# A change to a kernel

A Trainium2 kernel in raw Bass. Each change is traced through the code before it is run; then its result is given, and at the end why.

## The inputs

From the reference program:

~~~python
D_MODEL = 2048
BATCH = 1
SEQ = 512
DEPTH = 1
GRID_W = 64
CTX_LEN = 256
HEAD_DIM = 64
A_WIDTH = D_MODEL // 4
B_WIDTH = 3 * D_MODEL // 8
C_WIDTH = D_MODEL - A_WIDTH - B_WIDTH
MIX_WIDTH = A_WIDTH + B_WIDTH + C_WIDTH
A_GROUPS = A_WIDTH // HEAD_DIM
B_HEADS = B_WIDTH // HEAD_DIM
C_HEADS = C_WIDTH // HEAD_DIM
CHUNK = 128
DECAY_LORA = 64
ICLR_LORA = 64
GATE_LORA = 128
B_COLS = 3 * B_WIDTH + 2 * DECAY_LORA + 2 * ICLR_LORA + GATE_LORA
IN_COLS = 2 * A_WIDTH + B_COLS + 3 * C_WIDTH
WIN_ROWS = 8
WIN_COLS = 16
D_FF = 4 * D_MODEL
N_MOD = 6
ALPHA = (2 * DEPTH) ** 0.25
BETA = (8 * DEPTH) ** -0.25
ATTN_SCALE = HEAD_DIM ** -0.5
LN_EPS = 1e-5
GN_EPS = 64e-5
NEG_INF = -1e30
kernel_name = "hybrid_gmlp_rwkv7_natten_dit_block"
_drawn_inputs = setup_inputs
def setup_inputs(seed: int = 0) -> dict:
    key = jax.random.key(seed)
    ks = jax.random.split(key, 32)
    f32 = jnp.float32
    def nrm(i, shape, scale):
        return jax.random.normal(ks[i], shape, f32) * scale
    L = DEPTH
    taps = jnp.array([0.25, 0.5, 0.25], f32)[None, :, None]
    return {
        "x": nrm(0, (BATCH, SEQ, D_MODEL), 1.0),
        "c": nrm(1, (BATCH, D_MODEL), 1.0),
        "ctx": nrm(2, (BATCH, CTX_LEN, D_MODEL), 1.0),
        "c_ctx": nrm(3, (D_MODEL,), 1.0),
        "ada_w": nrm(4, (L, D_MODEL, N_MOD * D_MODEL), 0.5 * D_MODEL ** -0.5),
        "ada_b": nrm(5, (L, N_MOD * D_MODEL), 0.01),
        "w_in": nrm(6, (L, D_MODEL, IN_COLS), D_MODEL ** -0.5),
        "gm_ws": nrm(7, (L, A_GROUPS, CHUNK, CHUNK), CHUNK ** -0.5),
        "gm_bs": 1.0 + nrm(8, (L, A_GROUPS, CHUNK), 0.1),
        "rw_shift": taps + nrm(9, (L, 3, B_COLS), 0.05),
        "rw_w0": jax.random.uniform(ks[10], (L, 2, B_WIDTH), f32, -4.0, 1.0),
        "rw_w2": nrm(11, (L, 2, DECAY_LORA, B_WIDTH), DECAY_LORA ** -0.5),
        "rw_a0": nrm(12, (L, 2, B_WIDTH), 0.5),
        "rw_a2": nrm(13, (L, 2, ICLR_LORA, B_WIDTH), ICLR_LORA ** -0.5),
        "rw_g2": nrm(14, (L, GATE_LORA, B_WIDTH), GATE_LORA ** -0.5),
        "rw_kk": 0.85 + nrm(15, (L, B_WIDTH), 0.1),
        "rw_ka": 1.0 + nrm(16, (L, B_WIDTH), 0.1),
        "rw_rk": nrm(17, (L, B_HEADS, HEAD_DIM), 0.1),
        "rw_gn_g": 1.0 + nrm(18, (L, B_WIDTH), 0.1),
        "rw_gn_b": nrm(19, (L, B_WIDTH), 0.02),
        "na_rpb": nrm(20, (L, C_HEADS, 2 * WIN_ROWS - 1, 2 * WIN_COLS - 1), 0.1),
        "w_out": nrm(21, (L, MIX_WIDTH, D_MODEL), BETA * MIX_WIDTH ** -0.5),
        "ln1_g": 1.0 + nrm(22, (L, D_MODEL), 0.1),
        "ln1_b": nrm(23, (L, D_MODEL), 0.02),
        "w_up": nrm(24, (L, D_MODEL, D_FF), D_MODEL ** -0.5),
        "w_down": nrm(25, (L, D_FF, D_MODEL), BETA * D_FF ** -0.5),
        "ln2_g": 1.0 + nrm(26, (L, D_MODEL), 0.1),
        "ln2_b": nrm(27, (L, D_MODEL), 0.02),
    }
def setup_inputs(seed=0):
    import zlib
    import numpy as np
    out = dict(_drawn_inputs(seed))
    spreads = {}
    factors = {'ctx': 5.146,
     'c_ctx': 2.988,
     'ada_b': 6.391,
     'gm_bs': 8.0,
     'rw_w2': 7.764,
     'rw_a0': 5.632,
     'rw_a2': 4.008,
     'rw_kk': 18.363,
     'rw_ka': 6.3,
     'rw_rk': 3.594,
     'rw_gn_g': 8.0,
     'rw_gn_b': 64.0,
     'na_rpb': 64.0,
     'ln1_b': 2.867,
     'ln2_b': 2.841}
    for name, (base, spread) in spreads.items():
        noise = np.random.default_rng([zlib.crc32(name.encode()), seed]).standard_normal(out[name].shape)
        drawn = base * np.exp(spread * noise) if base else spread * noise
        out[name] = jnp.asarray(drawn.astype(out[name].dtype))
    for name, factor in factors.items():
        out[name] = (out[name] * factor).astype(out[name].dtype)
    return out
~~~

## The kernel

This version passes the check below. Parts that the changes do not touch are left out, as marked.

~~~python
from contextlib import ExitStack
import numpy as np
import concourse.bass as bass
from concourse import mybir
F32 = mybir.dt.float32
F32R = mybir.dt.float32r
U32 = mybir.dt.uint32
ALU = mybir.AluOpType
ACT = mybir.ActivationFunctionType
AX = mybir.AxisListType
P = 128
D = 2048
KT = D // P
SEQ, CTX = 512, 256
TOK = CTX + SEQ
NCH = TOK // P
CCH = CTX // P
HD = 64
APAIRS, BPAIRS, CPAIRS = 4, 6, 6
DFF = 8192
TILE = KT * P
HALF = TILE // 2
ADA_TILES = 6 * KT
RING0, RING1, RING2 = 7, 3, 4
SPLIT2 = 2
FIRST_ADA = 35
CTX_TILES = 2 + 2 * BPAIRS + 2 * CPAIRS
PAD_ADA = FIRST_ADA + 5 * (CTX_TILES // 2)
N0 = PAD_ADA + CTX_TILES
N1 = 2 * (3 + 3 * BPAIRS + 3 * CPAIRS + 2 * APAIRS)
EFF = 8
FT = DFF // EFF // P
N2 = 2 * KT + EFF * 4 * FT
ALPHA = 2.0 ** 0.25
CDEC = float(np.exp(-0.5)) / 2
GRID_W, ROWS, QC, WC = 64, 8, 16, 32
WIN0 = [0, 8, 24, 32]
NPAR = 18
LEVELS = [2, 4, 8, 16, 32, 64]
NG = NCH * 2 // 4
ZW = TOK + 4
Z_CTX, Z_LAT = 1, CTX + 3
SMALL_BOTH, SMALL_FIRST, SMALL_B = 2 * P, 32 + PAD_ADA + 9 + P, 512 + 14 * P + BPAIRS * NPAR
ORDER = [[0, 1, 2, 3, 4, 5], [1, 0, 5, 4, 3, 2]]
PRIME2 = 4
GROUP_B, GROUP_C = 1, 1 + BPAIRS
B_PER = dict(lw=16, done=1, dir=2, gm0=2, sq=1, ss=1, ssmax=2, norm=1, kkn=1, convk=1, convv=1,
# ... lines 48 to 50 left out
C_PER = dict(bias=16, cp=1, vwp=1, vwe=1, smm=8, sadd=8, max=8, exp=8, pn=8, tp=8, tpe=8, pv=8, done=1, vch=9)
A_PER = dict(gv=4, gu=4, tp=4, tpe=4, var=1, std=1, ln=4, mix=4, done=4, vch=0)
E_PER = dict(x=16, ln=32, ln2row=32, mixraw=16, mixh=16, mixl=16, gcb=32, gmm=32, grow=32, omm=6, oev=8, och=16, var=8, std=8,
             ln1=4, htp=16, hev=16, hch=16, hsplit=16, urelu=8, usq=8, uch=16, dmm=12, dev=16, qch=16, vch=0, fin=4, stored=64)
class Turn:
    def __init__(self, eng, j, tick, chain=None, per=0):
        self.eng, self.j, self.tick, self.chain, self.per, self.n = eng, j, tick, chain, per, 0
    def wait(self, sem, per, n):
        if isinstance(self.j, int):
            self.eng.wait_ge(sem, self.j * per + n)
        else:
            self.eng.wait_ge(sem, self.j * per + n)
            self.eng.sem_inc(self.tick, 1)
    def step(self, ins):
        self.n += 1
        ins.then_inc(self.chain, 1)
        self.wait(self.chain, self.per, self.n)
def build_block(nc, stream0, stream1, stream2, xT, ctxT, xtok, small, bias, lnrows, loraw, out):
    with ExitStack() as es:
        sem = lambda n: es.enter_context(nc.semaphore(n))
        banks = [es.enter_context(nc.psum_tensor(f"bank{i}", [P, 512], F32)) for i in range(8)]
        mixd = nc.dram_tensor("mixer_outputs", (KT, P, SEQ), F32, kind="Internal").ap()
        zctxd = nc.dram_tensor("context_projections", (CTX_TILES + 2, P, CTX), F32, kind="Internal").ap()
        n_alloc = [0]
        def take(n, dt=F32, scope=es):
            n_alloc[0] += 1
            return scope.enter_context(nc.sbuf_tensor(f"buf{n_alloc[0]}", [P, n], dt))[:, :]
        small_s = take(SMALL_BOTH)
        ident = small_s[:, 0:P]
        ones_head = small_s[:, P:2 * P]
        mod = take(PAD_ADA * 2)
        modv = mod[:, 0:2 * ADA_TILES].rearrange("p (c k s) -> p c k s", c=6, s=2)
        scl1 = take(2 * KT).rearrange("p (k s) -> p k s", s=2)
        scl2 = take(KT)
        eps_ln, eps_gn, zero = take(1), take(1), take(1)
# ... lines 86 to 89 left out
        wl = [f1(HALF, F32R) for _ in range(RING1)]
        xh, xl = (f1(KT * SEQ, F32R).rearrange("p (k t) -> p k t", k=KT) for _ in range(2))
        small2 = f1(SMALL_FIRST)
        cin, adab_s, lp = small2[:, 0:32], small2[:, 32:32 + PAD_ADA], small2[:, 32 + PAD_ADA:41 + PAD_ADA]
        ones_row = small2[:, 41 + PAD_ADA:]
        phase = ExitStack()
        f0 = lambda n, dt=F32: take(n, dt, phase)
        ring0 = [f0(TILE) for _ in range(RING0)]
        ring0k = [r.rearrange("p (k n) -> p k n", k=KT) for r in ring0]
        cm = f0(KT * CTX).rearrange("p (k t) -> p k t", k=KT)
        xraw = f0(8 * SEQ).rearrange("p (k t) -> p k t", k=8)
        csil = f0(KT * 2).rearrange("p (k s) -> p k s", k=KT)
        cth = f0(KT * 2)
        zst = [f0(CTX), f0(CTX)]
        phase.close()
        zpad = [f1(ZW), f1(ZW), f1(SEQ + 2)]
        mst = f1(SEQ)
        phase = ExitStack()
        f0 = lambda n, dt=F32: take(n, dt, phase)
# ... lines 109 to 116 left out
        AH, RH, BH, KH = f0(TOK), f0(SEQ), f0(TOK), f0(TOK)
        GVS, ZS, WT = AH, BH, KH
        AT, BT, KTT, VT = (f0(TOK) for _ in range(4))
        LT = f0(12 * P)
        RB = f0(8 * P)
        GT, RK = f0(4 * P), f0(4 * P)
        units = lambda a: a.rearrange("p (i h n) -> p i h n", h=2, n=P)
        NK = GT[:, 0:NCH * HD]
        Y = f0(SEQ)
        MB = [f0(P), f0(P)]
        US, MQ = RK[:, 0:P], RK[:, P:P + HD]
        smid, sdif, e1, e2, pp = (f0(NCH) for _ in range(5))
        X, XT, TT = f0(12 * P), f0(12 * P), f0(12 * P)
# ... lines 130 to 134 left out
        f0 = lambda n, dt=F32: take(n, dt, phase)
# ... lines 136 to 139 left out
        S = [f0(512) for _ in range(2)]
        PR = [f0(512) for _ in range(2)]
        PT = [f0(512).rearrange("p (c q) -> p c q", c=4) for _ in range(2)]
# ... lines 143 to 168 left out
        second.close()
        tick = sem("sequencer_ticks")
        loaded0 = [sem(f"tile_slot_{b}_loaded") for b in range(RING0)]
        used0 = sem("whole_tiles_used")
        rawld = [sem(f"raw_slot_{b}_loaded") for b in range(RING1)]
        high, split, used1 = sem("pieces_high_part"), sem("pieces_split"), sem("pieces_used")
        rawld2 = [sem(f"raw2_slot_{b}_loaded") for b in range(RING2)]
        high2, split2, used2 = sem("pieces2_high_part"), sem("pieces2_split"), sem("pieces2_used")
        setup, setc, setxr = sem("small_inputs_loaded"), sem("context_loaded"), sem("latents_loaded")
        v_setup, a_setup = sem("vector_setup_steps"), sem("scalar_setup_steps")
        mod_ev, v_mod = sem("modulation_copied"), sem("modulation_scales_ready")
        xmod, xhigh, xsplit = sem("latents_modulated"), sem("latents_high_part"), sem("latents_split")
        cm_ready, zst_ev = sem("context_modulated"), sem("context_products_copied")
# ... lines 182 to 187 left out
        B = {n: sem("b_" + n) for n in B_PER}
        C = {n: sem("c_" + n) for n in C_PER}
        A = {n: sem("a_" + n) for n in A_PER}
        E = {n: sem("e_" + n) for n in E_PER}
        Q = banks[2:]
        PA, PB = banks[0], banks[1]
        lat = slice(CTX, TOK)
        def tokc(i):
            return slice(P * i, P * i + P)
        block = es.enter_context(nc.Block())
        @block.sync
        def _(sp):
            sp.dma_start(small_s, small["both"]).then_inc(setup, 16)
            sp.dma_start(small2, small["first"]).then_inc(setup, 16)
            for b in range(RING0):
                sp.dma_start(ring0[b], stream0[b]).then_inc(loaded0[b], 16)
            sp.dma_start(cm, ctxT).then_inc(setc, 16)
            with sp.Fori(1, N0 // RING0) as s:
                for b in range(RING0):
                    sp.wait_ge(used0, s * RING0 + (b - RING0 + 1))
                    sp.dma_start(ring0[b][:, None, :], stream0[bass.ds(s * RING0 + b, 1)].rearrange("o p n -> p o n")
                                 ).then_inc(loaded0[b], 16)
            for b in range(RING1):
                sp.dma_start(raw[b], stream1[b]).then_inc(rawld[b], 16)
            with sp.Fori(1, N1 // RING1) as s:
                for b in range(RING1):
                    sp.wait_ge(split, s * RING1 + (b - RING1 + 1))
                    sp.dma_start(raw[b][:, None, :], stream1[bass.ds(s * RING1 + b, 1)].rearrange("o p n -> p o n")
                                 ).then_inc(rawld[b], 16)
            for b in range(N1 % RING1):
                sp.wait_ge(split, N1 // RING1 * RING1 + b - RING1 + 1)
                sp.dma_start(raw[b], stream1[N1 // RING1 * RING1 + b]).then_inc(rawld[b], 16)
            sp.wait_ge(A["done"], APAIRS)
            sp.wait_ge(used1, N1)
            sp.wait_ge(mst_out, 16 * (1 + BPAIRS + CPAIRS))
            sp.wait_ge(mix_out, 16 * APAIRS)
            for b in range(RING2):
                sp.dma_start(raw2[b], stream2[b]).then_inc(rawld2[b], 16)
            sp.dma_start(mixraw, mixd.rearrange("k p t -> p k t")).then_inc(E["mixraw"], 16)
            sp.dma_start(xr, xtok).then_inc(E["x"], 16)
            sp.dma_start(lng, lnrows[0:1, :].to_broadcast([P, D])).then_inc(E["ln"], 16)
            sp.dma_start(lnb, lnrows[1:2, :].to_broadcast([P, D])).then_inc(E["ln"], 16)
            with sp.Fori(1, N2 // RING2) as s:
                for b in range(RING2):
                    sp.wait_ge(split2, s * RING2 + (b - RING2 + 1))
                    sp.dma_start(raw2[b][:, None, :], stream2[bass.ds(s * RING2 + b, 1)].rearrange("o p n -> p o n")
                                 ).then_inc(rawld2[b], 16)
            for m in range(4):
                sp.wait_ge(E["fin"], m + 1)
                sp.dma_start(out[m], xr[:, m, :]).then_inc(E["stored"], 16)
            sp.wait_ge(E["stored"], 64)
        @block.gpsimd
        def _(pool):
            G = nc.gpsimd
            for n in range(2):
                if n:
                    pool.wait_ge(xsplit, 1)
                pool.dma_start(xraw, xT[:, 8 * n:8 * n + 8, :]).then_inc(setxr, 16)
                pool.wait_ge(setxr, 16 * (n + 1))
                pool.wait_ge(v_mod, 2)
                for k in range(8):
                    g = G.tensor_scalar(xraw[:, k, :], xraw[:, k, :], scl1[:, 8 * n + k, 0:1], modv[:, 0, 8 * n + k, 0:1],
                                        ALU.mult, ALU.add)
                g.then_inc(xmod, 1)
                pool.wait_ge(xmod, n + 1)
                G.tensor_copy(xh[:, 8 * n:8 * n + 8, :], xraw).then_inc(xhigh, 1)
                pool.wait_ge(xhigh, n + 1)
                G.tensor_tensor(xl[:, 8 * n:8 * n + 8, :], xraw, xh[:, 8 * n:8 * n + 8, :].bitcast(F32), ALU.subtract
                                ).then_inc(xsplit, 1)
            def split_piece(wait, n, b):
                wait(rawld[b], 16, n, True)
                G.tensor_copy(wh[b], raw[b]).then_inc(high, 1)
                wait(high, RING1, n, False)
                G.tensor_tensor(wl[b], raw[b], wh[b].bitcast(F32), ALU.subtract).then_inc(split, 1)
            def fixed(s_, per, n, slot):
                pool.wait_ge(s_, 16 * (n // RING1 + 1) if slot else n + 1)
            for b in range(RING1):
                split_piece(fixed, b, b)
            with pool.Fori(1, N1 // RING1) as s:
                t = Turn(pool, s, tick)
                for b in range(RING1):
                    t.wait(used1, RING1, b + 1 - RING1)
                    split_piece(lambda s_, per, n, slot: t.wait(s_, per, 16 if slot else n + 1), b, b)
            for b in range(N1 % RING1):
                n = N1 // RING1 * RING1 + b
                pool.wait_ge(used1, n + 1 - RING1)
                split_piece(fixed, n, b)
            with pool.Fori(0, N2 // RING2) as s:
                t = Turn(pool, s, tick)
                for b in range(RING2):
                    t.wait(high2, RING2, b + 1)
                    G.tensor_tensor(wl2[b % SPLIT2], raw2[b], wh2[b % SPLIT2].bitcast(F32), ALU.subtract).then_inc(split2, 1)
            pool.wait_ge(E["ln1"], 4)
            pool.dma_start(lng, lnrows[2:3, :].to_broadcast([P, D])).then_inc(E["ln2row"], 16)
            pool.dma_start(lnb, lnrows[3:4, :].to_broadcast([P, D])).then_inc(E["ln2row"], 16)
        class Projection:
            def __init__(self, t, group, tiles_=3, first_tile=0):
                self.t, self.group, self.n, self.tiles, self.first = t, group, 0, tiles_, first_tile
# ... lines 286 to 304 left out
            def rest(self):
                self.parts(8 * self.tiles - self.n)
# ... lines 307 to 372 left out
                def tmul(x):
                    l, g = divmod(x, NG)
                    if x >= 2:
                        w("tev", 18 * d + x - 1)
                    if l:
                        w("dev", 18 * d + x - NG + 1)
                    for u in range(4):
                        us = slice(P * (4 * g + u), P * (4 * g + u) + P)
                        mm = pe.matmul(Q[x % 2][:, P * u:P * u + P], LT[:, us], X[:, us], start=True, stop=True)
                    mm.then_inc(B["tmm"], 1)
                def dmul(x):
                    l, g = divmod(x, NG)
                    w("tev", 18 * d + x + 1)
                    if x >= 2:
                        w("dev", 18 * d + x - 1)
                    for u in range(4):
                        us = slice(P * (4 * g + u), P * (4 * g + u) + P)
                        if l < 5:
                            pe.matmul(Q[2 + x % 2][:, P * u:P * u + P], XT[:, us], TT[:, us], start=True, stop=True)
                        mm = pe.matmul(Q[4 + x % 2][:, P * u:P * u + P], TT[:, us], XT[:, us], start=True, stop=True)
                    mm.then_inc(B["dmm"], 1)
# ... lines 394 to 457 left out
            def scores(x):
                b, h = divmod(x, 2)
                hs = slice(64 * h, 64 * h + 64)
                if x >= 2:
                    w("sadd", x - 1)
                qt = qs[hs, P * b:P * b + P]
                pe.matmul(Q[x % 2][:, 0:256], qt, kv[hs, :, WIN0[b]:WIN0[b] + WC], start=True, stop=True)
                pe.matmul(Q[x % 2][:, 256:512], qt, ks[hs, 0:CTX], start=True, stop=True).then_inc(C["smm"], 1)
            def turn(x):
                w("pn", x + 1)
                if x >= 2:
                    w("tpe", x - 1)
                for c in range(4):
                    mm = pe.transpose(Q[2 + x % 2][:, P * c:P * c + P], PR[x % 2][:, P * c:P * c + P], ident)
                mm.then_inc(C["tp"], 1)
            def values(x):
                b, h = divmod(x, 2)
                w("tpe", x + 1)
                for c in range(4):
                    src = vw[:, 2 * b + c if c < 2 else 6 + c, 64 * h:64 * h + 64]
                    mm = pe.matmul(Q[4][64 * h:64 * h + 64, P * b:P * b + P], src, PT[x % 2][:, c, :],
                                   start=c == 0, stop=c == 3)
                mm.then_inc(C["pv"], 1)
# ... lines 481 to 493 left out
            def turn(j):
                pe.wait_ge(A["gv"], j + 1)
                for n in range(4):
                    mm = pe.transpose(Q[j][:, P * n:P * n + P], gv[j][:, P * n:P * n + P], ident)
                mm.then_inc(A["tp"], 1)
# ... lines 499 to 517 left out
        def triple(pe, bank, lh, ll, rh, rl, start, stop):
            pe.matmul(bank[:, :], lh, rh, start=start, stop=False)
            pe.matmul(bank[:, :], lh, rl, start=False, stop=False)
            return pe.matmul(bank[:, :], ll, rh, start=False, stop=stop)
        def pe_second_half(pe):
            def gate_row(c):
                for k in range(KT):
                    pe.wait_ge(E["gcb"], KT * c + k + 1)
                    if k >= 2:
                        pe.wait_ge(E["grow"], KT * c + k - 1)
                    pe.matmul(banks[k % 2][:, 0:P], gcb[k % 2], ident, start=True, stop=True).then_inc(E["gmm"], 1)
# ... lines 529 to 586 left out
        def _(pe):
            pe.wait_ge(setup, 32)
            pe.wait_ge(a_setup, 2)
            def ada_tile(t, b, bank, col, first_loop):
                t.wait(loaded0[b], 16, 16 if first_loop else 16 * (FIRST_ADA // RING0) + 16)
                for k in range(KT):
                    mm = pe.matmul(banks[bank][:, 2 * col:2 * col + 2], ring0k[b][:, k, :], csil[:, k, :],
                                   start=k == 0, stop=k == KT - 1)
                mm.then_inc(used0, 1)
            with pe.Fori(0, FIRST_ADA // RING0) as s:
                t = Turn(pe, s, tick)
                for b in range(RING0):
                    if b in (0, 4):
                        t.wait(mod_ev, 2, 1 + b // 4)
                    ada_tile(t, b, b // 4, b % 4, True)
            pe.wait_ge(cm_ready, 1)
            with pe.Fori(0, CTX_TILES // 2) as s:
                t = Turn(pe, s, tick)
                for b in range(RING0):
                    if b in (0, 3):
                        t.wait(loaded0[b], 16, 16 * (FIRST_ADA // RING0) + 16)
                        t.wait(zst_ev, 2, b // 3 + 1)
                        for k in range(KT):
                            mm = pe.matmul(banks[2 + b // 3][:, 0:CTX], ring0k[b][:, k, :], cm[:, k, :],
                                           start=k == 0, stop=k == KT - 1)
                        mm.then_inc(used0, 1)
                        continue
                    if b in (1, 4):
                        t.wait(mod_ev, 2, 2 * (FIRST_ADA // RING0) + 1 + b // 4)
                    ada_tile(t, b, b // 4, b - 1 if b < 3 else b - 4, False)
            pe.wait_ge(xsplit, 2)
            pe.wait_ge(mod_ev, 2 + 2 * (FIRST_ADA // RING0) + CTX_TILES)
            Projection(Turn(pe, 0, tick), 0).rest()
            Projection(Turn(pe, 0, tick), 1).rest()
            pe.wait_ge(lora_ready, 2)
            with pe.Fori(0, BPAIRS) as j:
                pe_rwkv(Turn(pe, j, tick))
            with pe.Fori(0, CPAIRS) as j:
                pe_attention(Turn(pe, j, tick))
            pe_gmlp(pe)
            pe_second_half(pe)
        def act_take_tile(t, group, q, psum=None):
            if q < 2:
                t.eng.dma_start(zpad[q][:, None, Z_CTX:Z_CTX + CTX],
                                zctxd[bass.ds(2 * (t.j + group) + q, 1)].rearrange("o p n -> p o n")).then_inc(z_ctx, 16)
            act_take_latents(t, group, q)
        def act_take_latents(t, group, q):
            t.wait(used1, 6, 6 * group + 2 * q + 2)
            dst = zpad[q][:, Z_LAT:Z_LAT + SEQ] if q < 2 else zpad[2][:, 1:1 + SEQ]
            nc.scalar.copy(dst, (PA, PB)[q % 2][:, :]).then_inc(z_ev, 1)
        def act_store_mix(t, sems, tile):
            t.wait(sems["done"], 1, 2)
            t.eng.dma_start(mixd[bass.ds(t.j + tile, 1)].rearrange("o p n -> p o n"), mst[:, None, :]).then_inc(mst_out, 16)
        def act_rwkv(t):
            act = t.eng
            w = lambda n, k: t.wait(B[n], B_PER[n], k)
            act.dma_start(lw[:, None, :], loraw[bass.ds(t.j, 1)].rearrange("o p n -> p o n")).then_inc(B["lw"], 16)
            w("convk", 1)
            nc.scalar.activation(t1, cK, ACT.Square, scale=pc[:, 13:14]).then_inc(B["sq"], 1)
# ... lines 646 to 726 left out
            def expo(x):
                w("max", x + 1)
                if x >= 2:
                    w("tp", x - 1)
                nc.scalar.activation(PR[x % 2], S[x % 2], ACT.Exp, bias=negmax[:, x:x + 1],
                                     accum_out=esum[:, x:x + 1]).then_inc(C["exp"], 1)
            def turned(x):
                w("tp", x + 1)
                if x >= 2:
                    w("pv", x - 1)
                nc.scalar.copy(PT[x % 2].rearrange("p c q -> p (c q)"), Q[2 + x % 2][:, :]).then_inc(C["tpe"], 1)
# ... lines 738 to 770 left out
        def act_second_half(act):
            act.wait_ge(A["done"], APAIRS)
            def high_part(t, pos, per, base):
                t.wait(rawld2[pos % RING2], 16 * per // RING2, 16 * ((base + pos) // RING2) + 16)
                if base + pos >= SPLIT2:
                    t.wait(used2, per, base + pos + 1 - SPLIT2)
                nc.scalar.copy(wh2[pos % SPLIT2], raw2[pos % RING2]).then_inc(high2, 1)
            def gate_row(c):
                for k in range(KT):
                    act.wait_ge(E["gmm"], KT * c + k + 1)
                    if c and k == 0:
                        act.wait_ge(E["oev"], 8 + 16)
                    nc.scalar.copy(grow[:, P * k:P * k + P], banks[k % 2][:, 0:P]).then_inc(E["grow"], 1)
            def std(c):
                for m in range(4):
                    act.wait_ge(E["var"], 4 * c + m + 1)
                    nc.scalar.activation(rs2[:, m:m + 1], mv2[:, m, 1:2], ACT.Sqrt, bias=eps_ln).then_inc(E["std"], 1)
# ... lines 788 to 798 left out
            for k in range(KT):
# ... lines 800 to 802 left out
                nc.scalar.activation(etmp[k % 2], banks[6 + k % 2][:, :], ACT.Identity, scale=scl2[:, k:k + 1],
                                     bias=modv[:, 3, k, 0:1]).then_inc(E["hev"], 1)
            with act.Fori(0, EFF) as e:
                t = Turn(act, e, tick)
                high_part(t, 0, 32, 32)
                high_part(t, 1, 32, 32)
                for f in range(FT):
# ... lines 810 to 812 left out
                    t.wait(E["usq"], FT, f + PRIME2 - 1)
                    nc.scalar.activation(etmp[f % 2], banks[f % 2][:, :], ACT.Relu).then_inc(E["urelu"], 1)
                for pos in range(2 * FT + 2, 4 * FT):
                    high_part(t, pos, 32, 32)
            std(1)
        @block.scalar
        def _(act):
            act.wait_ge(setup, 32)
            nc.scalar.activation(cth, cin, ACT.Tanh, scale=0.5).then_inc(a_setup, 1)
            act.wait_ge(v_mod, 2)
            act.wait_ge(setc, 16)
            for k in range(KT):
                a = nc.scalar.activation(cm[:, k, :], cm[:, k, :], ACT.Identity, scale=scl1[:, k, 1:2], bias=modv[:, 0, k, 1:2])
            a.then_inc(cm_ready, 1)
            with act.Fori(0, CTX_TILES // 2) as s:
                t = Turn(act, s, tick)
                for n in range(2):
                    t.wait(used0, RING0, FIRST_ADA + 3 * n + 1)
                    t.wait(zst_out[n], 16, 16)
                    nc.scalar.copy(zst[n], banks[2 + n][:, 0:CTX]).then_inc(zst_ev, 1)
                    t.wait(zst_ev, 2, 2 + n + 1)
                    act.dma_start(zctxd[bass.ds(s * 2 + n, 1)].rearrange("o p n -> p o n"), zst[n][:, None, :]
                                  ).then_inc(zst_out[n], 16)
            for n in range(2):
                act.dma_start(zctxd[CTX_TILES + n], zst[n]).then_inc(zst_out[n], 16)
            for n in range(2):
                act.wait_ge(zst_out[n], 16 * (CTX_TILES // 2 + 2))
            act.wait_ge(used0, N0)
            act.dma_start(small3, small["b"]).then_inc(bparams, 16)
            act.wait_ge(zeroed, 3)
            t = Turn(act, 0, tick)
            for q in range(3):
                if q < 2:
                    act.dma_start(zpad[q][:, Z_CTX:Z_CTX + CTX], zctxd[q]).then_inc(z_ctx, 16)
                act_take_latents(t, 0, q)
            act.wait_ge(lora_v, 3)
            nc.scalar.activation(tw, tw, ACT.Tanh).then_inc(lora_ready, 1)
            nc.scalar.activation(sgd, sgd, ACT.Tanh, scale=0.5).then_inc(a_setup, 1)
            for q in range(3):
                if q < 2:
                    act.dma_start(zpad[q][:, Z_CTX:Z_CTX + CTX], zctxd[2 + q]).then_inc(z_ctx, 16)
                act_take_latents(t, 1, q)
            with act.Fori(0, BPAIRS) as j:
                act_rwkv(Turn(act, j, tick))
            act.dma_start(cmask_s, small["cmask"]).then_inc(cmask_ld, 16)
            act.dma_start(amix_s, small["amix"]).then_inc(amix_ld, 16)
            with act.Fori(0, CPAIRS) as j:
                act_attention(Turn(act, j, tick))
            act_gmlp(act)
            act_second_half(act)
        def dve_rwkv(t, conv):
            V = nc.vector
# ... lines 865 to 880 left out
            w("ss", 1)
            V.tensor_scalar(t3[:, 0:384], Q[0][:, 0:384], 1e-12, None, ALU.max).then_inc(B["ssmax"], 1)
            V.tensor_scalar(t3[:, 384:TOK], Q[1][:, 0:384], 1e-12, None, ALU.max).then_inc(B["ssmax"], 1)
            w("norm", 1)
# ... lines 885 to 993 left out
        def dve_attention(t):
            V = nc.vector
# ... lines 996 to 999 left out
            def addmax(x):
                b, h = divmod(x, 2)
                w("smm", x + 1)
                if x >= 2:
                    w("exp", x - 1)
                V.tensor_copy(S[x % 2][:, 256:512], Q[x % 2][:, 256:512])
                ins = V.tensor_tensor(S[x % 2][:, 0:256], Q[x % 2][:, 0:256], bias_s[:, b, h, :], ALU.add)
                ins.then_inc(C["sadd"], 1)
                w("sadd", x + 1)
                V.tensor_reduce(negmax[:, x:x + 1], S[x % 2], AX.X, ALU.max, negate=True).then_inc(C["max"], 1)
            def norm(x):
                w("exp", x + 1)
                t.step(V.reciprocal(erec[:, x:x + 1], esum[:, x:x + 1]))
                V.tensor_scalar(PR[x % 2], PR[x % 2], erec[:, x:x + 1], None, ALU.mult).then_inc(C["pn"], 1)
# ... lines 1014 to 1024 left out
        def dve_gmlp(dve):
            V = nc.vector
# ... lines 1027 to 1051 left out
        def dve_second_half(dve):
            V = nc.vector
            n_v = [0]
            def step(ins):
                n_v[0] += 1
                ins.then_inc(E["vch"], 1)
                dve.wait_ge(E["vch"], n_v[0])
            dve.wait_ge(A["done"], APAIRS)
            def gate_cols(c):
                for k in range(KT):
                    if k >= 2 or c:
                        dve.wait_ge(E["gmm"], KT * c + k - 1)
                    V.tensor_copy(gcb[k % 2], modv[:, 2 + 3 * c, k, 0:1].to_broadcast([P, P])).then_inc(E["gcb"], 1)
# ... lines 1065 to 1085 left out
            def norm(c, sems):
                for m in range(4):
                    V.bn_aggr(mv2[:, m, :], st2[:, m, :]).then_inc(E["var"], 1)
                for m in range(4):
                    dve.wait_ge(E["std"], 4 * c + m + 1)
                    step(V.reciprocal(rs2[:, m:m + 1], rs2[:, m:m + 1]))
                    step(V.tensor_scalar(xr[:, m, :], xr[:, m, :], mv2[:, m, 0:1], rs2[:, m:m + 1], ALU.subtract, ALU.mult))
                    step(V.tensor_tensor(xr[:, m, :], xr[:, m, :], lng, ALU.mult))
                    V.tensor_tensor(xr[:, m, :], xr[:, m, :], lnb, ALU.add).then_inc(sems, 1)
                dve.wait_ge(sems, 4)
# ... lines 1096 to 1107 left out
            with dve.Fori(0, EFF) as e:
# ... lines 1109 to 1118 left out
                for n in range(4):
                    cols = slice(512 * n, 512 * n + 512)
                    for m in range(4):
                        if m < 3:
                            w("dmm", 3 * n + m + 1)
                        else:
                            t.wait(used2, 32, 32 + 2 * FT + 4 * n + 4)
                        V.tensor_tensor(dtmp[m % 2], banks[2 + m][:, :], grow[:, cols], ALU.mult).then_inc(E["dev"], 1)
                        w("dev", 4 * n + m + 1 + PRIME2)
                        t.step(V.tensor_tensor(xr[:, m, cols], xr[:, m, cols], dtmp[m % 2], ALU.add))
# ... lines 1129 to 1135 left out
        def _(dve):
            V = nc.vector
            n_v = [0]
            def step(ins):
                n_v[0] += 1
                ins.then_inc(v_setup, 1)
                dve.wait_ge(v_setup, n_v[0])
            step(V.memset(eps_ln, 1e-5))
# ... lines 1144 to 1148 left out
            dve.wait_ge(setup, 32)
            dve.wait_ge(a_setup, 1)
            step(V.tensor_scalar(cth, cth, 1.0, 0.5, ALU.add, ALU.mult))
            V.tensor_tensor(csil.rearrange("p k s -> p (k s)"), cth, cin, ALU.mult).then_inc(a_setup, 1)
            def modulation(s, per, base, parts):
                for bank, tile0, count, used in parts:
                    dve.wait_ge(used0, s * RING0 + used)
                    dve.sem_inc(tick, 1)
                    at = bass.ds(s * per + (base + tile0), count)
                    V.tensor_tensor(mod.rearrange("p (t s) -> p t s", s=2)[:, at, :],
                                    banks[bank][:, 0:2 * count].rearrange("p (t s) -> p t s", s=2),
                                    adab_s[:, :, None][:, at, :].to_broadcast([P, count, 2]), ALU.add).then_inc(mod_ev, 1)
            with dve.Fori(0, FIRST_ADA // RING0) as s:
                modulation(s, RING0, 0, ((0, 0, 4, 4), (1, 4, 3, 7)))
            dve.wait_ge(mod_ev, 2 + 2 * (FIRST_ADA // RING0))
            V.tensor_scalar_add(scl1[:, :, :], modv[:, 1, :, :], 1.0).then_inc(v_mod, 1)
            dve.wait_ge(v_mod, 1)
            V.tensor_copy(zero, zero).then_inc(v_mod, 1)
            with dve.Fori(0, CTX_TILES // 2) as s:
                modulation(s, 5, FIRST_ADA, ((0, 0, 2, FIRST_ADA + 3), (1, 2, 3, FIRST_ADA + 7)))
            dve.wait_ge(mod_ev, 2 + 2 * (FIRST_ADA // RING0) + CTX_TILES)
            step(V.tensor_scalar_add(scl2, modv[:, 4, :, 0], 1.0))
            for n in range(2):
                dve.wait_ge(zst_out[n], 16 * (CTX_TILES // 2 + 2))
            dve.wait_ge(used0, N0)
            dve.wait_ge(xsplit, 2)
            for z in zpad:
                V.memset(z, 0.0).then_inc(zeroed, 1)
# ... lines 1177 to 1179 left out
            def conv(step, z, taps, dst, lat_only, last, tmp):
                n = SEQ if lat_only else TOK + 2
                step(V.tensor_scalar(tmp[:, 0:n], z[:, 0:n], taps[:, 0:1], None, ALU.mult))
                step(V.scalar_tensor_tensor(tmp[:, 0:n], z[:, 1:1 + n], taps[:, 1:2], tmp[:, 0:n], ALU.mult, ALU.add))
                if lat_only:
                    V.scalar_tensor_tensor(dst, z[:, 2:2 + n], taps[:, 2:3], tmp[:, 0:n], ALU.mult, ALU.add).then_inc(last, 1)
                else:
                    V.scalar_tensor_tensor(dst[:, 0:CTX], z[:, 2:2 + CTX], taps[:, 2:3], tmp[:, 0:CTX], ALU.mult, ALU.add)
                    V.scalar_tensor_tensor(dst[:, lat], z[:, 4 + CTX:4 + TOK], taps[:, 2:3], tmp[:, CTX + 2:TOK + 2],
                                           ALU.mult, ALU.add).then_inc(last, 1)
            for n, dst in enumerate((tw, ta, sgd)):
                dve.wait_ge(z_ev, n + 1)
# ... lines 1192 to 1194 left out
                dve.wait_ge(lora_v, n + 1)
            dve.wait_ge(a_setup, 3)
            V.tensor_scalar(sgd, sgd, 1.0, 0.5, ALU.add, ALU.mult).then_inc(lora_ready, 1)
            dve.wait_ge(zeroed, 5)
            dve.wait_ge(lora_ready, 2)
# ... lines 1200 to 1205 left out
            dve_second_half(dve)
def tiles(w):
    r, c = w.shape
    return w.reshape(r // P, P, c // P, P).transpose(2, 1, 0, 3).reshape(c // P, P, r)
def wide_tiles(w):
    r, c = w.shape
    return w.reshape(r // 256, 2, P, c // 512, 512).transpose(3, 0, 2, 1, 4).reshape(-1, P, HALF)
def window_masks():
    m = np.zeros((P, 4, ROWS, WC), np.float32)
    for b in range(4):
        for c in range(QC):
            col = QC * b + c
            start = min(max(col - 8, 0), GRID_W - 16)
            keys = WIN0[b] + np.arange(WC)
            m[c::QC, b, :, :] = np.where((keys >= start) & (keys < start + 16), 0.0, -1e30)
    return m.reshape(P, 4 * 256)
def triangles():
    p, f = np.arange(P)[:, None], np.arange(P)[None, :]
    g = np.stack([f > p, f >= p, f < p, f <= p], 1)
    out = [g.reshape(P, 512)]
    for m in [1] + LEVELS:
        out += [(p // m % 2 == 1) & (f // m == p // m - 1), (f // m % 2 == 1) & (p // m == f // m - 1)]
    return np.concatenate([np.asarray(a, np.float32) for a in out], 1)
def kernel(**inputs):
# ... lines 1230 to 1233 left out
    win = tiles(a["w_in"][0])
    b0 = 2 * 512 // P
    c0 = b0 + 21
    col = lambda v, n: v.reshape(n, P)
    halves = lambda w: w.reshape(-1, P, 2, HALF).transpose(0, 2, 1, 3).reshape(-1, P, HALF)
    order = [b0 + 18, b0 + 19, b0 + 20]
    ctx_order = [b0 + 18, b0 + 19]
# ... lines 1241 to 1245 left out
        ctx_order += [c0 + 6 + j, c0 + 12 + j]
    order += [4, 5, 6, 7, 0, 1, 2, 3]
    stream1 = halves(win[order])
    ada = np.concatenate([tiles(a["ada_w"][0]), np.zeros((PAD_ADA - ADA_TILES, P, TILE), np.float32)])
    parts = [ada[0:FIRST_ADA]]
    for s in range(CTX_TILES // 2):
        n = FIRST_ADA + 5 * s
        parts += [win[ctx_order[2 * s]][None], ada[n:n + 2], win[ctx_order[2 * s + 1]][None], ada[n + 2:n + 5]]
    stream0 = np.concatenate(parts)
    up, down = tiles(a["w_up"][0]), a["w_down"][0]
    parts = [wide_tiles(a["w_out"][0])]
    for e in range(EFF):
# ... lines 1258 to 1263 left out
    lp = shift[:, 18:21].transpose(2, 1, 0).reshape(P, 9)
    loraw = np.concatenate([a["rw_w2"][0].reshape(P, 6, P), a["rw_a2"][0].reshape(P, 6, P), a["rw_g2"][0].reshape(P, 6, P)],
                           2).transpose(1, 0, 2)
    cvec = np.stack([a["c"][0].reshape(KT, P), a["c_ctx"].reshape(KT, P)], -1).transpose(1, 0, 2).reshape(P, 2 * KT)
    head = np.kron(np.eye(2), np.ones((HD, HD))).astype(np.float32)
    small_both = np.concatenate([np.eye(P, dtype=np.float32), head], 1)
    small_first = np.concatenate([cvec, a["ada_b"][0].reshape(ADA_TILES, P).T,
                                  np.zeros((P, PAD_ADA - ADA_TILES), np.float32), lp, np.ones((P, P), np.float32)], 1)
    small_b = np.concatenate([triangles(), par.transpose(1, 0, 2).reshape(P, -1)], 1)
    agb = np.repeat(a["gm_bs"][0].reshape(APAIRS, 2, 1, P), HD, 2).reshape(APAIRS, P, P).transpose(1, 0, 2).reshape(P, -1)
    amix = np.concatenate([a["gm_ws"][0].transpose(2, 0, 1).reshape(P, 8 * P), agb], 1)
# ... lines 1275 to 1284 left out
        stream0=stream0, stream1=stream1, stream2=stream2, xT=x.T.reshape(KT, P, SEQ).transpose(1, 0, 2),
# ... lines 1286 to 1290 left out
    ap = {k: nc.dram_tensor(k, v.shape, F32, kind="ExternalInput").ap() for k, v in arrays.items()}
    out = nc.dram_tensor("out", (4, P, D), F32, kind="ExternalOutput").ap()
# ... lines 1293 to 1297 left out
~~~

## The check

Each version is built for the chip and then run in the instruction-level simulator with its race detector on. The run must end, and the outputs must be finite and agree with the reference within bounds. A version can fail by a data race, a semaphore race, a deadlock, NaN or inf, wrong values, a read of memory that it has not written, or a refusal by the build. The simulator fills memory that was never written with NaN and refuses most reads of bytes that still belong to an earlier tile. The race detector takes semaphore waits and drains, with what follows from them, as order. Queue order serves between TensorE's matmuls and transposes, except in the row-tile case below; on another engine it does not order a compute instruction's write after an earlier compute instruction's read, whatever the distance. It also counts as data races, when nothing orders them, two engines on one PSUM bank and 32-partition quadrant, reads included; two matmuls from different row tiles of one tiling mode into one bank and quadrant; and two Pool instructions in which different Q7 cores both read or both write the same 16 partitions, the cores being counted from each operand's start partition. A wait on an engine's compute instruction covers its earlier compute instructions. Most reads of SBUF or PSUM bytes last written under another tensor's name are refused, padding included.

## Change 1, to the kernel above

~~~diff
--- before.py
+++ after.py
@@ -21,12 +21,13 @@
 TILE = KT * P
 HALF = TILE // 2
 ADA_TILES = 6 * KT
-RING0, RING1, RING2 = 7, 3, 4
+RING0, RING1, RING2 = 6, 3, 4
 SPLIT2 = 2
-FIRST_ADA = 35
 CTX_TILES = 2 + 2 * BPAIRS + 2 * CPAIRS
-PAD_ADA = FIRST_ADA + 5 * (CTX_TILES // 2)
-N0 = PAD_ADA + CTX_TILES
+TURNS_A, TURNS_B = 2 * KT // 4, CTX_TILES // 2
+PE_A, DVE_A = (0, 1, 3, 4), (2, 5)
+PE_B, DVE_B = (0, 3), (1, 2, 4, 5)
+PE_TILES, DVE_TILES = 2 * KT + CTX_TILES, 4 * KT
 N1 = 2 * (3 + 3 * BPAIRS + 3 * CPAIRS + 2 * APAIRS)
 EFF = 8
 FT = DFF // EFF // P
@@ -40,7 +41,7 @@
 NG = NCH * 2 // 4
 ZW = TOK + 4
 Z_CTX, Z_LAT = 1, CTX + 3
-SMALL_BOTH, SMALL_FIRST, SMALL_B = 2 * P, 32 + PAD_ADA + 9 + P, 512 + 14 * P + BPAIRS * NPAR
+SMALL_BOTH, SMALL_FIRST, SMALL_B = 2 * P, 32 + ADA_TILES + 9 + P, 512 + 14 * P + BPAIRS * NPAR
 ORDER = [[0, 1, 2, 3, 4, 5], [1, 0, 5, 4, 3, 2]]
 PRIME2 = 4
 GROUP_B, GROUP_C = 1, 1 + BPAIRS
@@ -78,8 +79,8 @@
         small_s = take(SMALL_BOTH)
         ident = small_s[:, 0:P]
         ones_head = small_s[:, P:2 * P]
-        mod = take(PAD_ADA * 2)
-        modv = mod[:, 0:2 * ADA_TILES].rearrange("p (c k s) -> p c k s", c=6, s=2)
+        mod = take(ADA_TILES * 2)
+        modv = mod.rearrange("p (c k s) -> p c k s", c=6, s=2)
         scl1 = take(2 * KT).rearrange("p (k s) -> p k s", s=2)
         scl2 = take(KT)
         eps_ln, eps_gn, zero = take(1), take(1), take(1)
@@ -90,8 +91,8 @@
         wl = [f1(HALF, F32R) for _ in range(RING1)]
         xh, xl = (f1(KT * SEQ, F32R).rearrange("p (k t) -> p k t", k=KT) for _ in range(2))
         small2 = f1(SMALL_FIRST)
-        cin, adab_s, lp = small2[:, 0:32], small2[:, 32:32 + PAD_ADA], small2[:, 32 + PAD_ADA:41 + PAD_ADA]
-        ones_row = small2[:, 41 + PAD_ADA:]
+        cin, adab_s, lp = small2[:, 0:32], small2[:, 32:32 + ADA_TILES], small2[:, 32 + ADA_TILES:41 + ADA_TILES]
+        ones_row = small2[:, 41 + ADA_TILES:]
         phase = ExitStack()
         f0 = lambda n, dt=F32: take(n, dt, phase)
         ring0 = [f0(TILE) for _ in range(RING0)]
@@ -101,6 +102,8 @@
         csil = f0(KT * 2).rearrange("p (k s) -> p k s", k=KT)
         cth = f0(KT * 2)
         zst = [f0(CTX), f0(CTX)]
+        acc = [f0(D), f0(D)]
+        ck = f0(4)
         phase.close()
         zpad = [f1(ZW), f1(ZW), f1(SEQ + 2)]
         mst = f1(SEQ)
@@ -169,7 +172,8 @@
         second.close()
         tick = sem("sequencer_ticks")
         loaded0 = [sem(f"tile_slot_{b}_loaded") for b in range(RING0)]
-        used0 = sem("whole_tiles_used")
+        used_pe, used_dve = sem("whole_tiles_used_by_tensor"), sem("whole_tiles_used_by_vector")
+        mod_sum, acc_clear = sem("modulation_sums_over_partitions"), sem("modulation_sums_cleared")
         rawld = [sem(f"raw_slot_{b}_loaded") for b in range(RING1)]
         high, split, used1 = sem("pieces_high_part"), sem("pieces_split"), sem("pieces_used")
         rawld2 = [sem(f"raw2_slot_{b}_loaded") for b in range(RING2)]
@@ -202,11 +206,25 @@
             for b in range(RING0):
                 sp.dma_start(ring0[b], stream0[b]).then_inc(loaded0[b], 16)
             sp.dma_start(cm, ctxT).then_inc(setc, 16)
-            with sp.Fori(1, N0 // RING0) as s:
+            with sp.Fori(1, TURNS_A + 1) as s:
                 for b in range(RING0):
-                    sp.wait_ge(used0, s * RING0 + (b - RING0 + 1))
+                    if b in PE_A:
+                        sp.wait_ge(used_pe, s * len(PE_A) + (PE_A.index(b) + 1 - len(PE_A)))
+                    else:
+                        sp.wait_ge(used_dve, s * len(DVE_A) + (DVE_A.index(b) + 2 - len(DVE_A)))
                     sp.dma_start(ring0[b][:, None, :], stream0[bass.ds(s * RING0 + b, 1)].rearrange("o p n -> p o n")
                                  ).then_inc(loaded0[b], 16)
+            with sp.Fori(1, TURNS_B - 1) as s:
+                for b in range(RING0):
+                    if b in PE_B:
+                        sp.wait_ge(used_pe, s * len(PE_B) + (2 * KT + PE_B.index(b) + 1 - len(PE_B)))
+                    else:
+                        sp.wait_ge(used_dve, s * len(DVE_B) + (KT + DVE_B.index(b) + 2 - len(DVE_B)))
+                    sp.dma_start(ring0[b][:, None, :], stream0[bass.ds((s + TURNS_A) * RING0 + b, 1)].rearrange("o p n -> p o n")
+                                 ).then_inc(loaded0[b], 16)
+            for n, b in enumerate(PE_B):
+                sp.wait_ge(used_pe, PE_TILES - 3 + n)
+                sp.dma_start(ring0[b], stream0[(TURNS_A + TURNS_B - 1) * RING0 + n]).then_inc(loaded0[b], 16)
             for b in range(RING1):
                 sp.dma_start(raw[b], stream1[b]).then_inc(rawld[b], 16)
             with sp.Fori(1, N1 // RING1) as s:
@@ -587,35 +605,37 @@
         def _(pe):
             pe.wait_ge(setup, 32)
             pe.wait_ge(a_setup, 2)
-            def ada_tile(t, b, bank, col, first_loop):
-                t.wait(loaded0[b], 16, 16 if first_loop else 16 * (FIRST_ADA // RING0) + 16)
+            with pe.Fori(0, TURNS_A) as s:
+                t = Turn(pe, s, tick)
+                for n, b in enumerate(PE_A):
+                    if n % 2 == 0:
+                        t.wait(mod_ev, 2, n // 2 + 1)
+                    t.wait(loaded0[b], 16, 16)
+                    for k in range(KT):
+                        mm = pe.matmul(banks[n // 2][:, 2 * (n % 2):2 * (n % 2) + 2], ring0k[b][:, k, :], csil[:, k, :],
+                                       start=k == 0, stop=k == KT - 1)
+                    mm.then_inc(used_pe, 1)
+            def sum_partitions(c):
+                pe.wait_ge(used_dve, KT * (c - 1) + 1)
                 for k in range(KT):
-                    mm = pe.matmul(banks[bank][:, 2 * col:2 * col + 2], ring0k[b][:, k, :], csil[:, k, :],
-                                   start=k == 0, stop=k == KT - 1)
-                mm.then_inc(used0, 1)
-            with pe.Fori(0, FIRST_ADA // RING0) as s:
-                t = Turn(pe, s, tick)
-                for b in range(RING0):
-                    if b in (0, 4):
-                        t.wait(mod_ev, 2, 1 + b // 4)
-                    ada_tile(t, b, b // 4, b % 4, True)
+                    mm = pe.matmul(banks[2 + c][:, k:k + 1], acc[c % 2][:, P * k:P * k + P], ones_row[:, 0:1],
+                                   start=True, stop=True)
+                mm.then_inc(mod_sum, 1)
             pe.wait_ge(cm_ready, 1)
-            with pe.Fori(0, CTX_TILES // 2) as s:
-                t = Turn(pe, s, tick)
-                for b in range(RING0):
-                    if b in (0, 3):
-                        t.wait(loaded0[b], 16, 16 * (FIRST_ADA // RING0) + 16)
-                        t.wait(zst_ev, 2, b // 3 + 1)
+            sum_partitions(2)
+            for c, (first_turn, last_turn) in enumerate(((0, 4), (4, 8), (8, TURNS_B))):
+                with pe.Fori(first_turn, last_turn) as s:
+                    t = Turn(pe, s, tick)
+                    for n, b in enumerate(PE_B):
+                        t.wait(loaded0[b], 16, 16 * TURNS_A + 16)
+                        t.wait(zst_ev, 2, n + 1)
                         for k in range(KT):
-                            mm = pe.matmul(banks[2 + b // 3][:, 0:CTX], ring0k[b][:, k, :], cm[:, k, :],
+                            mm = pe.matmul(banks[2 + n][:, 0:CTX], ring0k[b][:, k, :], cm[:, k, :],
                                            start=k == 0, stop=k == KT - 1)
-                        mm.then_inc(used0, 1)
-                        continue
-                    if b in (1, 4):
-                        t.wait(mod_ev, 2, 2 * (FIRST_ADA // RING0) + 1 + b // 4)
-                    ada_tile(t, b, b // 4, b - 1 if b < 3 else b - 4, False)
+                        mm.then_inc(used_pe, 1)
+                sum_partitions(3 + c)
             pe.wait_ge(xsplit, 2)
-            pe.wait_ge(mod_ev, 2 + 2 * (FIRST_ADA // RING0) + CTX_TILES)
+            pe.wait_ge(mod_ev, 2 + 2 * TURNS_A)
             Projection(Turn(pe, 0, tick), 0).rest()
             Projection(Turn(pe, 0, tick), 1).rest()
             pe.wait_ge(lora_ready, 2)
@@ -827,7 +847,7 @@
             with act.Fori(0, CTX_TILES // 2) as s:
                 t = Turn(act, s, tick)
                 for n in range(2):
-                    t.wait(used0, RING0, FIRST_ADA + 3 * n + 1)
+                    t.wait(used_pe, 2, 2 * KT + n + 1)
                     t.wait(zst_out[n], 16, 16)
                     nc.scalar.copy(zst[n], banks[2 + n][:, 0:CTX]).then_inc(zst_ev, 1)
                     t.wait(zst_ev, 2, 2 + n + 1)
@@ -837,7 +857,8 @@
                 act.dma_start(zctxd[CTX_TILES + n], zst[n]).then_inc(zst_out[n], 16)
             for n in range(2):
                 act.wait_ge(zst_out[n], 16 * (CTX_TILES // 2 + 2))
-            act.wait_ge(used0, N0)
+            act.wait_ge(used_pe, PE_TILES)
+            act.wait_ge(mod_sum, 4)
             act.dma_start(small3, small["b"]).then_inc(bparams, 16)
             act.wait_ge(zeroed, 3)
             t = Turn(act, 0, tick)
@@ -1150,27 +1171,51 @@
             dve.wait_ge(a_setup, 1)
             step(V.tensor_scalar(cth, cth, 1.0, 0.5, ALU.add, ALU.mult))
             V.tensor_tensor(csil.rearrange("p k s -> p (k s)"), cth, cin, ALU.mult).then_inc(a_setup, 1)
-            def modulation(s, per, base, parts):
-                for bank, tile0, count, used in parts:
-                    dve.wait_ge(used0, s * RING0 + used)
-                    dve.sem_inc(tick, 1)
-                    at = bass.ds(s * per + (base + tile0), count)
+            def scaled_rows(t, b, slot, turns_before, c, k, at):
+                t.wait(loaded0[b], 16, 16 * turns_before + 16)
+                if k:
+                    t.wait(used_dve, slot, at)
+                V.scalar_tensor_tensor(acc[c % 2], ring0[b], ck[:, k:k + 1], acc[c % 2], ALU.mult, ALU.add).then_inc(used_dve, 1)
+            def row_scales(t, count, before):
+                t.wait(used_dve, count, before + 1)
+                V.tensor_copy(ck[:, 0:count, None], csil[:, bass.ds(t.j * count, count), 0:1]).then_inc(acc_clear, 1)
+            dve.sem_inc(used_dve, 1)
+            dve.wait_ge(a_setup, 2)
+            V.memset(acc[0], 0.0).then_inc(acc_clear, 1)
+            with dve.Fori(0, TURNS_A) as s:
+                t = Turn(dve, s, tick)
+                row_scales(t, len(DVE_A), 0)
+                t.wait(acc_clear, 1, 2)
+                for n, b in enumerate(DVE_A):
+                    t.wait(used_pe, len(PE_A), 2 * n + 2)
+                    at = bass.ds(s * 4 + 2 * n, 2)
                     V.tensor_tensor(mod.rearrange("p (t s) -> p t s", s=2)[:, at, :],
-                                    banks[bank][:, 0:2 * count].rearrange("p (t s) -> p t s", s=2),
-                                    adab_s[:, :, None][:, at, :].to_broadcast([P, count, 2]), ALU.add).then_inc(mod_ev, 1)
-            with dve.Fori(0, FIRST_ADA // RING0) as s:
-                modulation(s, RING0, 0, ((0, 0, 4, 4), (1, 4, 3, 7)))
-            dve.wait_ge(mod_ev, 2 + 2 * (FIRST_ADA // RING0))
+                                    banks[n][:, 0:4].rearrange("p (t s) -> p t s", s=2),
+                                    adab_s[:, :, None][:, at, :].to_broadcast([P, 2, 2]), ALU.add).then_inc(mod_ev, 1)
+                    scaled_rows(t, b, len(DVE_A), 0, 2, n, n + 1)
+            dve.wait_ge(mod_ev, 2 + 2 * TURNS_A)
             V.tensor_scalar_add(scl1[:, :, :], modv[:, 1, :, :], 1.0).then_inc(v_mod, 1)
             dve.wait_ge(v_mod, 1)
             V.tensor_copy(zero, zero).then_inc(v_mod, 1)
-            with dve.Fori(0, CTX_TILES // 2) as s:
-                modulation(s, 5, FIRST_ADA, ((0, 0, 2, FIRST_ADA + 3), (1, 2, 3, FIRST_ADA + 7)))
-            dve.wait_ge(mod_ev, 2 + 2 * (FIRST_ADA // RING0) + CTX_TILES)
+            for c in range(3, 6):
+                turns = 4 * (c - 3)
+                if c > 3:
+                    dve.wait_ge(mod_sum, c - 3)
+                V.memset(acc[c % 2], 0.0).then_inc(acc_clear, 1)
+                with dve.Fori(0, 4) as s:
+                    t = Turn(dve, s, tick)
+                    row_scales(t, len(DVE_B), KT * (c - 2))
+                    t.wait(acc_clear, 1, 1 + TURNS_A + 5 * (c - 3) + 2)
+                    for n, b in enumerate(DVE_B):
+                        scaled_rows(t, b, len(DVE_B), TURNS_A + turns, c, n, KT * (c - 2) + n + 1)
+            for c in range(2, 6):
+                dve.wait_ge(mod_sum, c - 1)
+                ins = V.tensor_tensor(modv[:, c, :, 0], banks[2 + c][:, 0:KT], adab_s[:, KT * c:KT * c + KT], ALU.add)
+            step(ins)
             step(V.tensor_scalar_add(scl2, modv[:, 4, :, 0], 1.0))
             for n in range(2):
                 dve.wait_ge(zst_out[n], 16 * (CTX_TILES // 2 + 2))
-            dve.wait_ge(used0, N0)
+            dve.wait_ge(used_pe, PE_TILES)
             dve.wait_ge(xsplit, 2)
             for z in zpad:
                 V.memset(z, 0.0).then_inc(zeroed, 1)
@@ -1246,12 +1291,15 @@
         ctx_order += [c0 + 6 + j, c0 + 12 + j]
     order += [4, 5, 6, 7, 0, 1, 2, 3]
     stream1 = halves(win[order])
-    ada = np.concatenate([tiles(a["ada_w"][0]), np.zeros((PAD_ADA - ADA_TILES, P, TILE), np.float32)])
-    parts = [ada[0:FIRST_ADA]]
-    for s in range(CTX_TILES // 2):
-        n = FIRST_ADA + 5 * s
-        parts += [win[ctx_order[2 * s]][None], ada[n:n + 2], win[ctx_order[2 * s + 1]][None], ada[n + 2:n + 5]]
-    stream0 = np.concatenate(parts)
+    ada = tiles(a["ada_w"][0][:, 0:2 * D])
+    rows = a["ada_w"][0][:, 2 * D:].reshape(KT, P, 4, D).transpose(2, 0, 1, 3).reshape(DVE_TILES, P, D)
+    order0 = []
+    for s in range(TURNS_A):
+        order0 += [ada[4 * s], ada[4 * s + 1], rows[2 * s], ada[4 * s + 2], ada[4 * s + 3], rows[2 * s + 1]]
+    for s in range(TURNS_B - 1):
+        n = KT + 4 * s
+        order0 += [win[ctx_order[2 * s]], rows[n], rows[n + 1], win[ctx_order[2 * s + 1]], rows[n + 2], rows[n + 3]]
+    stream0 = np.stack(order0 + [win[ctx_order[-2]], win[ctx_order[-1]]])
     up, down = tiles(a["w_up"][0]), a["w_down"][0]
     parts = [wide_tiles(a["w_out"][0])]
     for e in range(EFF):
@@ -1267,8 +1315,7 @@
     cvec = np.stack([a["c"][0].reshape(KT, P), a["c_ctx"].reshape(KT, P)], -1).transpose(1, 0, 2).reshape(P, 2 * KT)
     head = np.kron(np.eye(2), np.ones((HD, HD))).astype(np.float32)
     small_both = np.concatenate([np.eye(P, dtype=np.float32), head], 1)
-    small_first = np.concatenate([cvec, a["ada_b"][0].reshape(ADA_TILES, P).T,
-                                  np.zeros((P, PAD_ADA - ADA_TILES), np.float32), lp, np.ones((P, P), np.float32)], 1)
+    small_first = np.concatenate([cvec, a["ada_b"][0].reshape(ADA_TILES, P).T, lp, np.ones((P, P), np.float32)], 1)
     small_b = np.concatenate([triangles(), par.transpose(1, 0, 2).reshape(P, -1)], 1)
     agb = np.repeat(a["gm_bs"][0].reshape(APAIRS, 2, 1, P), HD, 2).reshape(APAIRS, P, P).transpose(1, 0, 2).reshape(P, -1)
     amix = np.concatenate([a["gm_ws"][0].transpose(2, 0, 1).reshape(P, 8 * P), agb], 1)
~~~

### Trace

1. Hunks in order.
 - Constants: ring 6, TURNS_A = 8, TURNS_B = 13, PE_TILES = 58, DVE_TILES = 64.
 - Sizes: `mod` 200 to 192 floats, `small2` to 265.
 - New buffers `acc` (2 x 2048) and `ck` (4).
 - Semaphores: `used0` becomes `used_pe` and `used_dve`; `mod_sum` and `acc_clear` are new.
 - SP: two loader loops and a tail.
 - TensorE: 32 ada tiles in banks 0 and 1, context tiles in banks 2 and 3, partition sums in banks 4 to 7.
 - ACT: waits moved to `used_pe` and `mod_sum`.
 - DVE: scale-and-add of rows, one bias add per chunk.
 - Host: `stream0` rebuilt, `small_first` without padding.

2. Host stream. Phase A gives 8 x 6 = 48 tiles, phase B 12 x 6 = 72, and two win tiles end it: 122. Each is [128, 2048], since TILE = D. `rows` is indexed chunk * 16 + k. Phase A uses rows 0..15 (chunk 2), phase B uses 16 + 4s..16 + 4s + 3, so 16..63 (chunks 3, 4, 5). `ctx_order` has 26 entries: 24 in turns, two at the end. Slots 0, 1, 3, 4 hold ada tiles in phase A and slots 0, 3 hold win tiles in phase B, matching `PE_A` and `PE_B`.

3. Is a slot overwritten early? Phase A, s=1: slot 0 waits `used_pe` 1, slot 2 waits `used_dve` 2 + 0 = 2. `dve.sem_inc(used_dve, 1)` supplies the first 1, so 2 means the first row tile is consumed. At s=8, slot 4 waits 32 + 3 + 1 - 4 = 32 and slot 5 waits 16 + 1 = 17, the last uses of phase A. Phase B, s=1: slot 0 waits 33, slot 1 waits 4 + 16 + 0 + 2 - 4 = 18, slot 5 waits 21. At s=11, slot 3 waits 22 + 32 + 0 = 54 and slot 5 waits 61. The tail waits 55 and 56, which are turn 11's uses. All match the previous occupant.

4. Loaded counts. TensorE at B turn 0 waits 16 * 8 + 16 = 144, nine loads: one initial plus eight. At turn 12 it waits 336, 21 loads: 1 + 8 + 11 + 1. DVE for c=4 at s=0 waits 16 * 12 + 16 = 208, thirteen loads, which is B turn 4. For c=5 at s=3 it waits 48 + 256 + 16 = 320, twenty loads, B turn 11.

5. Phase A banks. Every TensorE wait on `mod_ev` is 2s + 1 or 2s + 2, with 2 preset as the old code's target `2 + 2 * (FIRST_ADA // RING0)` also needs; the preset itself is in lines left out. At s=1 bank 0 waits 3, met by turn 0's first add. DVE reads bank n after `used_pe` 4s + 2n + 2, so both tiles of that bank are complete. The mod index 4s + 2n runs to 30, two wide: chunks 0 and 1 with both columns.

6. Does DVE read its own results without a wait? `row_scales` in A waits `used_dve` 2s + 1: 1, 3, ..., 15, so the last read of `ck` and write of `acc` are complete. The copy brings `acc_clear` to s + 2, which is waited for before the first add and also covers the memset. The second add waits 2s + 2. After A the values are 17 and 9. For c=3 the memset makes 10, the copy 11, and the wait is 1 + 8 + 0 + 2 = 11; s=3 gives 14. For c=4: memset 15, copy 16, wait 16. For c=5: 20, 21, wait 21. Adds in B wait 4s + 16(c - 2) + n + 1: for c=3, n=1 that is 18, and for c=5, s=3, n=3 it is 12 + 48 + 4 = 64, with 65 at the end. The Trainium skill's vector page says the DRAIN does not make same-engine read-after-write safe, and each of these reads has its semaphore.

7. Are `acc` buffers cleared under TensorE? `sum_partitions(c)` waits 16(c - 1) + 1: 17, 33, 49, 65, each the end of its chunk. acc[0] is cleared for c=4 after `mod_sum` 1, and acc[1] for c=5 after `mod_sum` 2. Those sums are of chunks 2 and 3, the previous owners.

8. Deadlock? TensorE runs B turns 0..3, then waits 33. DVE's c=3 adds need only loads of those turns, which SP issues once both engines have freed the turn before. DVE before c=4 needs sum(2), which needs 17 and `cm_ready`; `cm_ready` needs `v_mod` 2, set before the c=3 loop. DVE before c=5 needs sum(3), issued after turn 3. Sum(5) needs 65, with no TensorE dependency beyond turn 11. No cycle appears.

9. Sums as values. `matmul(bank[:, k:k+1], acc[:, 128k..], ones_row[:, 0:1])` gives at partition m the sum over p of acc[p, 128k + m], the wanted layout of `modv[:, c, k, 0]`. ck[p, n] is csil[p, count*s + n, 0], the c entry of row k*128 + p. Sixteen `start=True` groups share a bank: the Trainium skill's PSUM page says first_mm clears bits, not data, and every column is a single matmul, so nothing is lost. The operands are fp32 in SBUF and the output is fp32 in PSUM. `ones_row` starts at 41 + 96 = 137 and ends at 265, as `small_first` packs it, and `setup` 32 precedes its use.

10. Bank conflicts. DVE reads bank 2 + c after `mod_sum` c - 1 while TensorE may write a later bank: different banks. ACT reads bank 2 + n after `used_pe` 33 + 2s + n, and TensorE re-enters after `zst_ev`. Could later TensorE writes to Q meet the DVE reads of banks 4..7? The printed path holds `pe_rwkv` behind `lora_ready` 2, incremented once by ACT after `lora_v` 3, a DVE step later than these reads, and once by DVE. Projections 0 and 1 use PA and PB, held by `mod_ev` 18.

11. Unwritten modulation columns. `modv[:, c, :, 1]` for c >= 2 is no longer written. Printed readers take column 0 there (`scl2`, the gate columns, `modv[:, 3, k, 0:1]`), while column 1 is read only for chunks 0 and 1. Some second-half lines are left out. `step(ins)` orders chunk 4's add before `scl2`.

12. Reused memory. `zpad` lies over slots 0 and 1; DVE has waited `mod_sum` 4, `used_pe` 58 and `xsplit`. The `small3` DMA waits `used_pe` 58 and `mod_sum` 4, hence all adds (65). With six slots xraw starts 8 KiB earlier, at 64 KiB of the phase, and this DMA does not wait for `xsplit`. The offset of `small3` stands in lines 109 to 116, left out; `zpad` and `mst` take only about 10 KiB ahead of those lines, so reaching 64 KiB is unlikely.

13. Space. Visible: 499 + 9216 (with raw and wh) + 16384 + 265 = 26364 floats, plus the phase's 12288 + 4096 + 4096 + 64 + 512 + 4096 + 4 = 25156. That is 51520 floats = 206080 bytes against about 208 KiB, so about 6,700 are spare.

14. Weighing. No printed line yields a fault. The riskiest access is the clearing of acc[0] for chunk 4 while TensorE may be reading it, closed by `dve.wait_ge(mod_sum, c - 3)`. The residual risk is hidden placement and hidden readers. The forecast is a pass.

Verdict before the run: it passes the check (chance of passing: 83 in 100).

### Result

The version passed the check.

## Why change 1 passed

A near version failed with a data race:

~~~text
RaceCondition: Single-core race (core 0)
WRITE(buf34) without proper synchronization with prior op READ(buf34) which is DVE instruction #11, but this WRITE is only synchronized with DVE instructions through #9.
Prior Instruction I-6244 : DVE TensorScalarPtr out=[dt.float32@buf32_set:[[2048, 128], [1, 2048]]] in=[dt.float32@buf25_set:[[2048, 128], [1, 2048]], dt.float32@buf34_set+1:[[4, 128], [1, 1]], dt.float32@buf32_set:[[2048, 128], [1, 2048]]] op0=AluOpType.mult reverse0=False op1=AluOpType.add reverse1=False apply_transpose=False is_tensor_scalar_addr=False is_scalar_tensor_tensor=True is_tensor_tensor_scan=False negate_second_output=False  update:S[whole_tiles_used_by_vector]++1
[cut]
~~~

From that version to this one:

~~~diff
--- before.py
+++ after.py
@@ -1174,9 +1174,10 @@
             def scaled_rows(t, b, slot, turns_before, c, k, at):
                 t.wait(loaded0[b], 16, 16 * turns_before + 16)
-                t.wait(used_dve, slot, at)
+                if k:
+                    t.wait(used_dve, slot, at)
                 V.scalar_tensor_tensor(acc[c % 2], ring0[b], ck[:, k:k + 1], acc[c % 2], ALU.mult, ALU.add).then_inc(used_dve, 1)
-            def row_scales(s, count):
-                step_ = V.tensor_copy(ck[:, 0:count, None], csil[:, bass.ds(s * count, count), 0:1])
-                step_.then_inc(acc_clear, 1)
+            def row_scales(t, count, before):
+                t.wait(used_dve, count, before + 1)
+                V.tensor_copy(ck[:, 0:count, None], csil[:, bass.ds(t.j * count, count), 0:1]).then_inc(acc_clear, 1)
             dve.sem_inc(used_dve, 1)
             dve.wait_ge(a_setup, 2)
@@ -1184,5 +1185,5 @@
             with dve.Fori(0, TURNS_A) as s:
                 t = Turn(dve, s, tick)
-                row_scales(s, len(DVE_A))
+                row_scales(t, len(DVE_A), 0)
                 t.wait(acc_clear, 1, 2)
                 for n, b in enumerate(DVE_A):
@@ -1204,5 +1205,5 @@
                 with dve.Fori(0, 4) as s:
                     t = Turn(dve, s, tick)
-                    row_scales(s, len(DVE_B))
+                    row_scales(t, len(DVE_B), KT * (c - 2))
                     t.wait(acc_clear, 1, 1 + TURNS_A + 5 * (c - 3) + 2)
                     for n, b in enumerate(DVE_B):
~~~

The place most likely to break is `ck`, four floats rewritten every turn by `row_scales` while `scaled_rows` of the turn before may still be reading it. The line that keeps it right is `t.wait(used_dve, count, before + 1)`, placed ahead of the `V.tensor_copy`. At turn 1 of phase A it waits for 2 + 1 = 3: the `sem_inc` gives 1 and turn 0's two adds give 2. Chunk 3 starts with 17, the whole of phase A.

The near version had the same target 3 inside `scaled_rows`, after the copy. Its message names the READ of buf34+1 by an add whose tile is buf25 and whose accumulator is buf32. Counting the allocations, these are `ck[:, 1:2]`, slot 5 and `acc[0]`, so the add is a phase A turn's second. The unordered WRITE is likely turn 1's copy. The DVE had then waited only for `used_dve` 2, the first add, which fits "only synchronized with DVE instructions through #9" against #11.

The deciding rule is the check's own: queue order outside TensorE does not put a compute instruction's write after an earlier compute instruction's read. Moving the wait ahead of the copy loses nothing for `k == 0`, because that add follows the same wait; later adds keep theirs. The buffers of `acc` are guarded separately, by `dve.wait_ge(mod_sum, c - 3)` before the memsets of chunks 4 and 5.

On a chip. No chip run of this version is shown, and a pass in the simulator leaves that open.

The trace in hindsight. The forecast was right. Step 6 decided it: it took the waits 1, 3, ..., 15 before each copy and concluded that the last read of `ck` was complete, which is exactly what the near version lacked. Its `acc_clear` values 11, 16, 21 and its `used_dve` values 18 and 64 recount correctly, as do steps 3, 4, 7 and 13. Step 14 ranked the `acc[0]` clear above `ck`; the near run points to `ck`. Step 5 relied on the left-out preset of `mod_ev`, step 11 on hidden readers, step 12 on the unseen offset of `small3`, and step 13 on the sizes of `raw` and `wh`. The pass settles these for the check.

To carry over. When a small scratch operand is rewritten each loop turn on VectorE, check that the wait for the last reader of the previous turn stands before the rewriting instruction, and not only before the next use.
